# A change to a kernel

A Trainium2 kernel in raw Bass. Each change is traced through the code before it is run; then its result is given, and at the end why.

## The inputs

From the reference program:

~~~python
D_MODEL = 1024
BATCH = 1
SEQ = 512
DEPTH = 1
ATTN_HEADS = 8
ATTN_HEAD_DIM = 64
ATTN_WIDTH = ATTN_HEADS * ATTN_HEAD_DIM
KV_RANK = 256
IDX_HEADS = 8
IDX_DIM = 64
TOPK_MAX = 256
ATTN_QBLOCK = 64
N_BUCKETS = 32
MAX_DISTANCE = 128
SSM_HEADS = 16
SSM_HEAD_DIM = 64
SSM_INNER = SSM_HEADS * SSM_HEAD_DIM
SSM_GROUPS = 2
SSM_STATE = 128
CONV_WIDTH = 4
CONV_CH = SSM_INNER + 2 * SSM_GROUPS * SSM_STATE
SSD_CHUNK = 128
N_EXPERTS = 32
TOP_K = 4
D_EXPERT = D_MODEL
SWIGLU_LIMIT = 7.0
SWIGLU_ALPHA = 1.702
MOE_BLOCK = 128
EPS = 1e-6
SPLIT_SIZES = (ATTN_WIDTH, KV_RANK, IDX_HEADS * IDX_DIM, IDX_DIM, IDX_HEADS, SSM_INNER, CONV_CH, SSM_HEADS, 2 * D_MODEL)
D_IN = sum(SPLIT_SIZES)
DEPTH_2 = 2
N_MIXERS = 2
RMS_EPS = 1e-6
LN_EPS = 1e-5
CHUNK = 128
A_WIDTH = 2 * D_MODEL
A_GROUPS = 8
A_GROUP_DIM = A_WIDTH // A_GROUPS
B_WIDTH = 3 * D_MODEL // 2
B_HEADS = 12
B_HEAD_DIM = B_WIDTH // B_HEADS
RG_C = 8.0
N_A_LAYERS = (DEPTH_2 + 1) // 2
N_B_LAYERS = DEPTH_2 // 2
def setup_inputs(seed=0):
    out = dict(first_inputs(seed))
    for name, value in second_inputs(seed + 1).items():
        if name != "x":
            out[name + "_2"] = value
    return out
def setup_inputs(seed=0):
    import zlib
    import numpy as np
    out = dict(_drawn_inputs(seed))
    spreads = {}
    factors = {'rel_bias': 2.952,
     'kv_norm': 8.0,
     'q_norm': 8.0,
     'k_norm': 8.0,
     'idx_k_ln_w': 8.0,
     'idx_k_ln_b': 8.0,
     'conv_b': 5.358,
     'd_skip': 19.211,
     'ssm_norm': 3.635,
     'b_router': 4.434,
     'b_gu': 8.0,
     'b_dn': 8.0,
     'a_ln_w_2': 4.409,
     'a_ln_b_2': 25.623,
     'a_b_s_2': 3.338,
     'b_gate_a_b_2': 64.0,
     'b_gate_x_b_2': 31.614}
    for name, (base, spread) in spreads.items():
        noise = np.random.default_rng([zlib.crc32(name.encode()), seed]).standard_normal(out[name].shape)
        drawn = base * np.exp(spread * noise) if base else spread * noise
        out[name] = __import__('jax').numpy.asarray(drawn.astype(out[name].dtype))
    for name, factor in factors.items():
        out[name] = (out[name] * factor).astype(out[name].dtype)
    return out
~~~

## The kernel

This version passes the check below. Parts that the changes do not touch are left out, as marked.

~~~python
import math
from contextlib import ExitStack
import numpy as np
import concourse.bass as bass
from concourse import mybir
from concourse.alu_op_type import AluOpType as ALU
F32, F32R, I32, BF16 = mybir.dt.float32, mybir.dt.float32r, mybir.dt.int32, mybir.dt.bfloat16
ACT, AX = mybir.ActivationFunctionType, mybir.AxisListType
P = 128
T = 512
TT = T // P
D = 1024
DK = D // P
H, HD = 8, 64
TOPK = 128
# ... lines 16 to 18 left out
CT = 12
E, EK = 32, 4
# ... lines 21 to 25 left out
NEG = -1.0e30
# ... lines 27 to 36 left out
for _name, _n in [("c", 8), ("b_ada", 48), ("norm_mix", 8), ("norm_ffn", 8), ("kv_norm", 2), ("conv_w", 48),
# ... lines 38 to 41 left out
    VEC[_name] = (sum(n for _, n in VEC.values()), _n)
NVEC = sum(n for _, n in VEC.values())
CON = {}
for _name, _n in [("ident", P), ("ones", P), ("heads", P), ("tri", P), ("after", P), ("before", P),
                  ("causal", T), ("slot", P), ("flip", P), ("ebase", E), ("eone", E), ("tok", 2), ("two", E), ("bucket", T + P)]:
    CON[_name] = (sum(n for _, n in CON.values()), _n)
NCON = sum(n for _, n in CON.values())
def shape_constants():
# ... lines 50 to 60 left out
    put("causal", np.where(np.arange(T)[None] <= k[:, None] + T - P, 0.0, NEG))
# ... lines 62 to 76 left out
    def up(self):
        self.n += 1
        return self.sem, 1
    def now(self):
        return self.sem, self.n
# ... lines 82 to 89 left out
    def take(self, *shape, dt=None):
        n = int(np.prod(shape[1:]))
        words = n if dt is not BF16 else (n + 1) // 2
        v = self.view[0:shape[0], self.at:self.at + words]
        self.at += (words + 7) // 8 * 8
        assert self.at <= self.words, self.at
        if dt is not None:
            v = v.bitcast(dt)
        if len(shape) == 3:
            v = v.rearrange("p (a b) -> p a b", a=shape[1])
        elif len(shape) == 4:
            v = v.rearrange("p (a b c) -> p a b c", a=shape[1], b=shape[2])
        return v
# ... lines 103 to 112 left out
def upto(steps, n=None):
    while n is None or n > 0:
        if next(steps, upto) is upto:
            return
        n = n if n is None else n - 1
# ... lines 118 to 122 left out
cond x_turn xT sq sq_mm rs_v rs_y ada mod_mm mod h_raw h
row_mm row dense kv_raw kv raw qn ki_mm up_mm k_raw v ki_mean kn ki qi wi_mm wi
flip bias_d bias_a qk qk_done neg_max exp prob prob_turn prob_copy av o_copy score relu score_done pad conv
# ... lines 126 to 134 left out
def build(nc, io, out):
    stack = ExitStack()
    with stack:
        def sb(name, shape, dt=F32, where=stack):
            return where.enter_context(nc.sbuf_tensor(name, shape, dt))
        S = {name: stack.enter_context(nc.semaphore(name)) for name in SIGNALS}
        dstep, astep, pstep = Tally(S["dve_step"]), Tally(S["act_step"]), Tally(S["pool_step"])
# ... lines 142 to 147 left out
        sq = sb("sq", [P, 2, T])
# ... lines 149 to 166 left out
        def C(name, rows=P, lo=0, n=None):
            a, w = CON[name]
            return con[0:rows, a + lo:a + lo + (n or w)]
        ident, ones, heads, tri, after_mask = C("ident"), C("ones"), C("heads"), C("tri"), C("after")
        bias_dram = nc.dram_tensor("bias_rows", (H, T + P), F32).ap()
# ... lines 172 to 192 left out
        dense_free = ([(S["kv_raw"], j + 1) for j in range(2)] + [(S["raw"], j + 1) for j in range(4)] +
                      [(S["qi"], j + 1) for j in range(4)] + [(S["pad"], j + 1) for j in range(CT)] +
# ... lines 195 to 277 left out
        for i in range(len(chunks)):
# ... lines 279 to 282 left out
            elif i < n_dense:
                slot = (i - n_early - sum(a < i for a in ada_chunks)) % LATE_RING
# ... lines 285 to 327 left out
        def act_square(act, n, x):
            if n >= 2:
                act.wait_ge(S["sq_mm"], n - 1)
            act.activation(sq[:, n % 2, :], x, ACT.Square).then_inc(S["sq"], 1)
        def pe_square(pe, n, left, bank, start=True, stop=True):
            pe.wait_ge(S["sq"], n + 1)
            pe.matmul(bank[:, :], left, sq[:, n % 2, :], start=start, stop=stop).then_inc(S["sq_mm"], 1)
# ... lines 335 to 355 left out
        def dense_steps(pe, w, arrived, c, pairs, step, ready=None):
# ... lines 357 to 363 left out
            for k in range(k_tiles):
# ... lines 365 to 369 left out
                if (k + 1) % step == 0:
                    yield
        def pe_dense(pe, name, j, c, pairs, ready=None):
            w, arrived = chunk(name, j)
            upto(dense_steps(pe, w, arrived, c, pairs, DK, ready))
        def h_tile(k):
            return hT[:, k, :]
        room = Room(work, ROOM - 2 * SLOT - TT * D - 512)
# ... lines 378 to 493 left out
        room = Room(work)
        oT = room.take(P, 4, T)
        yT = room.take(P, 8, T)
        wi_dt = room.take(P, TT, 24)
# ... lines 498 to 514 left out
        def pe_projections(pe):
            w, arrived = chunk("kv")
            kv_tiles = [dense_steps(pe, w, arrived, j, h_tile, 2, S["h"]) for j in range(2)]
            for i in range(4):
# ... lines 519 to 521 left out
                for j in range(2):
                    upto(kv_tiles[j], 1)
            for steps in kv_tiles:
                upto(steps)
            pe.wait_ge(S["rel_in"], 16)
            for i, (lo, n) in enumerate(((0, T), (T, P))):
                pe.matmul(psum[2 + i][0:8, 0:n], rel, C("bucket", NB, lo, n), start=True, stop=True).then_inc(S["row_mm"], 1)
# ... lines 529 to 558 left out
                pe_dense(pe, "qi", j // 2, j % 2, h_tile)
                if j == 0:
                    pe_head_square(pe, RS["ki"], SQ["ki"])
                pe_head_square(pe, RS["k"] + j, SQ["k"] + j)
            pe.wait_ge(S["v"], 3)
            for t in range(TT):
                ins = mm(pe, psum[3][:, 24 * t:24 * t + 24],
                         [(hT[:, k, t * P:(t + 1) * P], narrow[:, k, 128:152]) for k in range(DK)])
            ins.then_inc(S["wi_mm"], 1)
        def pe_head_square(pe, i, n):
            pe.wait_ge(S["rs_v"], i - 1)
            pe_square(pe, n, heads, psum[i % 2])
        def act_projections(act):
            for j in range(2):
                act.wait_ge(S["dense"], DENSE["kv"] + j + 1)
                act.activation(kvT[:, j, :], psum[6 + (DENSE["kv"] + j) % 2][:, :], ACT.Copy, scale=1.0
                               ).then_inc(S["kv_raw"], 1)
            act_bias_out(act)
            act.wait_ge(S["kv_raw"], 2)
            for j in range(2):
                act_square(act, SQ["kv"] + j, kvT[:, j, :])
            for j in range(4):
                act.wait_ge(S["dense"], DENSE["q"] + j + 1)
                if j == 3:
                    act.wait_ge(S["qn"], 1)
                act.activation(rawT[:, j % 3, :], psum[6 + (DENSE["q"] + j) % 2][:, :], ACT.Copy, scale=1.0
                               ).then_inc(S["raw"], 1)
                act_rsqrt(act, RS["kv"] + j)
                act.wait_ge(S["raw"], j + 1)
                act_square(act, SQ["q"] + j, rawT[:, j % 3, :])
            act.wait_ge(S["ki_mm"], 1)
            act.wait_ge(S["qn"], 2)
            act.activation(rawT[:, 1, :], psum[2][:, :], ACT.Copy, scale=1.0).then_inc(S["raw"], 1)
            act_rsqrt(act, RS["q"] + 3)
            for c in range(4):
                act.wait_ge(S["up_mm"], c + 1)
                act.activation(kT[:, c, :], psum[3 + c % 2][:, :], ACT.Copy, scale=1.0).then_inc(S["k_raw"], 1)
            for j in range(4):
                act.wait_ge(S["dense"], DENSE["qi"] + j + 1)
                act.activation(qiT[:, j, :], psum[6 + (DENSE["qi"] + j) % 2][:, :], ACT.Copy, scale=HD ** -0.5
                               ).then_inc(S["qi"], 1)
                if j == 0:
                    act.wait_ge(*S_ki_centred)
                    act_square(act, SQ["ki"], rawT[:, 1, :])
                    act.wait_ge(S["k_raw"], 4)
                act_square(act, SQ["k"] + j, kT[:, j, :])
                act_rsqrt(act, RS["ki"] + j)
            act_rsqrt(act, RS["k"] + 3)
        S_ki_centred = (S["ki"], 1)
        def dve_projections(dve):
            for i, (lo, n) in enumerate(((0, T), (T, P))):
                dve.wait_ge(S["row_mm"], i + 1)
                dve.tensor_copy(bias_row[:, lo:lo + n], psum[2 + i][0:8, 0:n]).then_inc(S["row"], 1)
            dve.tensor_scalar(gains[:, 0:1], V("q_norm"), HD ** -0.5, None, ALU.mult).then_inc(*dstep.up())
            y = dve_rsqrt(dve, RS["kv"], SQ["kv"] + 2, psum[RS["kv"] % 2][:, :], 256, EPS)
            for j in range(2):
                dve.scalar_tensor_tensor(out=kvT[:, j, :], in0=kvT[:, j, :], scalar=V("kv_norm", j), in1=y,
                                         op0=ALU.mult, op1=ALU.mult).then_inc(S["kv"], 1)
            for j in range(4):
                y = dve_rsqrt(dve, RS["q"] + j, SQ["q"] + j + 1, psum[(RS["q"] + j) % 2][:, :], HD, EPS)
                dve.scalar_tensor_tensor(out=qT[:, j, :], in0=rawT[:, j % 3, :], scalar=gains[:, 0:1], in1=y,
                                         op0=ALU.mult, op1=ALU.mult).then_inc(S["qn"], 1)
            for t in range(TT):
                dve.wait_ge(S["up_mm"], 5 + t)
                dve.tensor_copy(v_tok[:, t, :], psum[3 + t % 2][:, :]).then_inc(S["v"], 1)
            dve.wait_ge(S["ki_mean"], 1)
            dve.scalar_tensor_tensor(out=rawT[:, 1, :], in0=psum[2][:, :], scalar=-1.0 / HD, in1=rawT[:, 1, :],
                                     op0=ALU.mult, op1=ALU.add).then_inc(S["ki"], 1)
            y = dve_rsqrt(dve, RS["ki"], SQ["ki"] + 1, psum[RS["ki"] % 2][:, :], HD, EPS)
            dve.tensor_tensor(kiT, rawT[:, 1, :], y, ALU.mult).then_inc(*dstep.up())
            dve.wait_ge(*dstep.now())
            dve.tensor_scalar(kiT, kiT, V("idx_k_ln_w"), V("idx_k_ln_b"), ALU.mult, ALU.add).then_inc(S["ki"], 1)
            for j in range(4):
                y = dve_rsqrt(dve, RS["k"] + j, SQ["k"] + j + 1, psum[(RS["k"] + j) % 2][:, :], HD, EPS)
                dve.scalar_tensor_tensor(out=kT[:, j, :], in0=kT[:, j, :], scalar=V("k_norm"), in1=y,
                                         op0=ALU.mult, op1=ALU.mult).then_inc(S["kn"], 1)
            dve.wait_ge(S["wi_mm"], 1)
            dve.tensor_copy(wi_dt.rearrange(FLAT), psum[3][:, 0:96]).then_inc(*dstep.up())
            dve.wait_ge(*dstep.now())
            dve.tensor_scalar(wi_dt[:, :, 0:8], wi_dt[:, :, 0:8], H ** -0.5, None, ALU.mult).then_inc(S["wi"], 1)
# ... lines 639 to 645 stand in the diff
        prob_t_buf = [room.take(P, T) for _ in range(2)]
        stats = room.take(P, TT * H, 3)
        units = [(t, h) for t in range(TT) for h in range(H)]
        def act_bias_out(act):
            act.wait_ge(S["row"], 2)
            act.dma_start(bias_dram[:, :], bias_row).then_inc(S["bias_out"], 16)
        def act_bias_in(act):
            row = bias_dram[0:1, 0:1]
            src = bass.AP(row.tensor, row.offset, [[1, P], [T + P, H], [1, T]])
            act.wait_ge(S["wi_mm"], 1)
            act.wait_ge(S["kn"], 4)
            act.wait_ge(S["bias_out"], 16)
            act.dma_start(bias, src).then_inc(S["bias_in"], 16)
        def half_of(h):
            return slice((h % 2) * 64, (h % 2) * 64 + 64)
        def channels(tile):
            return yT[:, tile, :] if tile < 8 else bcT[:, tile - 8, :]
        def pe_conv_steps(pe):
# ... lines 664 to 675 stand in the diff
                    pe.wait_ge(S["relu"], i - 1)
                pe.matmul(psum[i % 2][:, 0:width], qiT[half_of(h), h // 2, t * P:(t + 1) * P], kiT[half_of(h), 0:width],
                          start=True, stop=True).then_inc(S["score"], 1)
                yield
        def pe_query_key(pe, u):
            t, h = units[u]
            width = (t + 1) * P
            if u >= 2:
                pe.wait_ge(S["qk_done"], u - 1)
            pe.matmul(psum[3 + u % 2][:, 0:width], qT[half_of(h), h // 2, t * P:(t + 1) * P],
                      kT[half_of(h), h // 2, 0:width], start=True, stop=True).then_inc(S["qk"], 1)
        def pe_turn_probs(pe, u):
            t, h = units[u]
            pe.wait_ge(S["prob"], u + 1)
            if u:
                pe.wait_ge(S["prob_copy"], u)
            turn(pe, psum[2], [logit_buf[u % 3][:, s * P:(s + 1) * P] for s in range(t + 1)], ident
                 ).then_inc(S["prob_turn"], 1)
        def pe_values(pe, u):
            t, h = units[u]
            pe.wait_ge(S["prob_copy"], u + 1)
            if h == 0 and t:
                pe.wait_ge(S["o_copy"], t)
            mm(pe, psum[5][half_of(h), (h // 2) * P:(h // 2 + 1) * P],
               [(v_tok[:, s, h * HD:(h + 1) * HD], prob_t_buf[u % 2][:, s * P:(s + 1) * P]) for s in range(t + 1)]
               ).then_inc(S["av"], 1)
        def pe_attention(pe):
            convolution = pe_conv_steps(pe)
            upto(convolution, 8)
            pe.wait_ge(S["bias_in"], 16)
            pe.wait_ge(S["wi"], 1)
            for h in range(H):
                if h >= 5:
                    pe.wait_ge(S["bias_d" if h % 2 else "bias_a"], (h - 5) // 2 + 1)
                pe.matmul(psum[h % 5][:, :], C("flip"), bias[:, h, :], start=True, stop=True).then_inc(S["flip"], 1)
# ... lines 711 to 732 stand in the diff
                act.wait_ge(S["wi"], 1)
            else:
# ... lines 735 to 746 stand in the diff
                act.activation(sq[:, i % 2, 0:width], psum[i % 2][:, 0:width], ACT.Relu).then_inc(S["relu"], 1)
                yield
        def act_turned_probs(act, u):
            t, h = units[u]
            width = (t + 1) * P
            act.wait_ge(S["prob_turn"], u + 1)
            if u >= 2:
                act.wait_ge(S["av"], u - 1)
            act.activation(prob_t_buf[u % 2][:, 0:width], psum[2][:, 0:width], ACT.Copy, scale=1.0
                           ).then_inc(S["prob_copy"], 1)
        def act_attention(act):
            for tile in range(2):
                act_pad(act, tile)
# ... lines 760 to 766 stand in the diff
                    act.wait_ge(S["av"], H * (t + 1))
                    act.activation(oT[:, :, t * P:(t + 1) * P], psum[5][:, :].rearrange("p (a b) -> p a b", a=4),
                                   ACT.Copy, scale=1.0).then_inc(S["o_copy"], 1)
                while padded_tiles < conv_done(u):
                    act_pad(act, padded_tiles)
                    padded_tiles += 1
                if u < len(units):
                    t, h = units[u]
                    width = (t + 1) * P
# ... lines 776 to 784 stand in the diff
            pv, o = padded[tile % 2], channels(tile)
            dve.wait_ge(S["pad"], tile + 1)
            dve.tensor_scalar(o, pv[:, 0:T], V("conv_w", tile), None, ALU.mult).then_inc(*dstep.up())
            for tap in range(1, 4):
                dve.wait_ge(*dstep.now())
                dve.scalar_tensor_tensor(out=o, in0=pv[:, tap:tap + T], scalar=V("conv_w", tap * CT + tile), in1=o,
                                         op0=ALU.mult, op1=ALU.add
                                         ).then_inc(*(dstep.up() if tap < 3 else (S["conv"], 1)))
        def dve_threshold(dve, src, k, kth, cap_a, cap_b, o, count):
            dve.wait_ge(*dstep.now())
            dve.tensor_scalar(o, src, kth, None, ALU.is_gt, ALU.add, accum_out=count[:, 0:1]).then_inc(*dstep.up())
            dve.wait_ge(*dstep.now())
            dve.tensor_scalar(count[:, 1:2], count[:, 0:1], -1.0, float(k), ALU.mult, ALU.add).then_inc(*dstep.up())
            dve.tensor_scalar(cap_a, src, kth, None, ALU.is_equal).then_inc(*dstep.up())
            dve.wait_ge(*dstep.now())
            dve.tensor_tensor_scan(cap_b, cap_a, cap_a, 0.0, ALU.add, ALU.bypass).then_inc(*dstep.up())
            dve.wait_ge(*dstep.now())
            dve.scalar_tensor_tensor(out=cap_b, in0=cap_b, scalar=count[:, 1:2], in1=cap_a, op0=ALU.is_le, op1=ALU.mult
                                     ).then_inc(*dstep.up())
            dve.wait_ge(*dstep.now())
# ... lines 805 to 824 stand in the diff
                    dve.wait_ge(S["score_done"], i)
# ... lines 826 to 846 stand in the diff
            lw, st = logit_buf[u % 3][:, 0:width], stats[:, u, :]
            dve.wait_ge(S["qk"], u + 1)
            if u >= 3:
                dve.wait_ge(S["prob_turn"], u - 2)
            dve.tensor_tensor(lw, psum[3 + u % 2][:, 0:width], bias[:, h, T - width:T], ALU.add).then_inc(S["qk_done"], 1)
            dve.wait_ge(S["qk_done"], u + 1)
            dve.wait_ge(dstep.sem, kept_at[t])
            dve.tensor_tensor_reduce(out=lw, in0=lw, in1=keep_buf[t % 2][:, 0:width], scale=1.0, scalar=-3.0e38,
                                     op0=ALU.add, op1=ALU.max, accum_out=st[:, 0:1]).then_inc(*dstep.up())
            dve.wait_ge(*dstep.now())
            dve.tensor_scalar(st[:, 0:1], st[:, 0:1], -1.0, None, ALU.mult).then_inc(S["neg_max"], 1)
        def dve_probs(dve, u):
            t, h = units[u]
            lw, st = logit_buf[u % 3][:, 0:(t + 1) * P], stats[:, u, :]
            dve.wait_ge(S["exp"], u + 1)
            dve.reciprocal(st[:, 2:3], st[:, 1:2]).then_inc(*dstep.up())
            dve.wait_ge(*dstep.now())
            dve.tensor_scalar(lw, lw, st[:, 2:3], None, ALU.mult).then_inc(S["prob"], 1)
        def dve_attention(dve):
# ... lines 866 to 872 stand in the diff
            for h in range(0, H, 2):
                dve.wait_ge(S["flip"], h + 1)
# ... lines 875 to 897 stand in the diff
        dt = room.take(P, TT, SH)
        dA = room.take(P, TT, SH)
        a_neg = room.take(P, SH)
        sp_tmp = [room.take(P, TT, SH) for _ in range(4)]
        dec = room.take(P, SH)
        x_dt, x_end = room.take(P, D), room.take(P, D)
        cb = room.take(P, 2, P)
        state = room.take(P, D)
        zT = room.take(P, DK, T)
        chunk_at = room.at
        spread = room.take(P, SH, P)
        lmat = room.take(P, SH, P)
        grow = room.take(P, SH, P)
        ssd_free = []
        for c in range(TT):
            ssd_free += [(S["cb"], c + 1), (S["dec"], c + 1)]
            ssd_free += [(S["lexp"], 4 * c + q + 1) for q in range(4)] + [(S["gexp"], 4 * c + q + 1) for q in range(4)]
            ssd_free += [(S["y"], 2 * c + q + 1) for q in range(2)]
            if c < TT - 1:
                ssd_free += [(S["state"], 2 * c + g + 1) for g in range(SG)]
        ssd_at = [0]
        Z_STEPS = (2, 4, 4)
        def ssd_bank(pe):
            i = ssd_at[0]
            ssd_at[0] += 1
            if i >= 5:
                pe.wait_ge(*ssd_free[i - 5])
            return psum[i % 5]
        SSD_USE = {}
        for c in range(TT):
            for name, n in (("cb", 1), ("dec", 1), ("lexp", 4), ("gexp", 4), ("y", 2), ("state", 2 if c < TT - 1 else 0)):
                for q in range(n):
                    SSD_USE[name, c, q] = len(SSD_USE) % 5
        def dve_softplus_tail(dve, o, x, tmp):
            ax, u, s, z = tmp
            dve.tensor_scalar(ax, u, 2.0, None, ALU.add).then_inc(*dstep.up())
            dve.wait_ge(*dstep.now())
            dve.reciprocal(ax, ax).then_inc(*dstep.up())
            dve.wait_ge(*dstep.now())
            dve.tensor_tensor(s, u, ax, ALU.mult).then_inc(*dstep.up())
            dve.wait_ge(*dstep.now())
            dve.tensor_tensor(z, s, s, ALU.mult).then_inc(*dstep.up())
            dve.wait_ge(*dstep.now())
            dve.tensor_scalar(u, z, 1.0 / 17, None, ALU.mult).then_inc(*dstep.up())
            for d in (15, 13, 11, 9, 7, 5, 3):
                dve.wait_ge(*dstep.now())
                dve.scalar_tensor_tensor(out=u, in0=u, scalar=1.0 / d, in1=z, op0=ALU.add, op1=ALU.mult).then_inc(*dstep.up())
            dve.wait_ge(*dstep.now())
            dve.scalar_tensor_tensor(out=u, in0=u, scalar=1.0, in1=s, op0=ALU.add, op1=ALU.mult).then_inc(*dstep.up())
            dve.tensor_scalar(ax, x, 0.0, None, ALU.max).then_inc(*dstep.up())
            dve.wait_ge(*dstep.now())
            dve.scalar_tensor_tensor(out=o, in0=u, scalar=2.0, in1=ax, op0=ALU.mult, op1=ALU.add).then_inc(*dstep.up())
            dve.wait_ge(*dstep.now())
        def pe_ssd(pe):
            z_steps = pe_z_steps(pe)
            for t in range(TT):
                for i, j in enumerate((0, 4, 8)):
                    n = min(4, 10 - j)
                    g = 3 * t + i
                    if g < 5:
                        pe.wait_ge(S["o_copy"], TT)
                    elif (g - 5) % 3 == 1:
                        pe.wait_ge(S["tok_d"], (g - 5) // 3 + 1)
                    else:
                        pe.wait_ge(S["tok_a"], 2 * ((g - 5) // 3) + (1 if (g - 5) % 3 == 0 else 2))
                    pe.wait_ge(S["xbc"], min(10, j + n))
                    turn(pe, psum[g % 5], [channels(j + q)[:, t * P:(t + 1) * P] for q in range(n)], ident
                         ).then_inc(S["tok_turn"], 1)
            pe.wait_ge(S["tok_a"], 2 * TT)
            pe.wait_ge(S["tok_d"], TT)
            pe.wait_ge(S["xbc"], CT)
            pe.wait_ge(S["dt"], 2)
            for c in range(TT):
                here = slice(c * P, (c + 1) * P)
                bank = ssd_bank(pe)
                for g in range(SG):
                    ins = pe.matmul(bank[:, g * P:(g + 1) * P], bcT[:, g, here], bcT[:, 2 + g, here], start=True, stop=True)
                ins.then_inc(S["cb_mm"], 1)
                bank = ssd_bank(pe)
                pe.matmul(bank[:, 0:SH], after_mask, dA[:, c, :], start=True, stop=True).then_inc(S["dec_mm"], 1)
                upto(z_steps, Z_STEPS[0])
# ... lines 979 to 984 left out
                upto(z_steps, Z_STEPS[1])
# ... lines 986 to 1005 left out
                upto(z_steps, Z_STEPS[2])
            upto(z_steps)
        def pe_z_steps(pe):
            for tile in range(DK):
                w, arrived = chunk("z", tile // 2)
                yield from dense_steps(pe, w, arrived, tile % 2, h_tile, 2)
# ... lines 1012 to 1018 left out
        def act_ssd(act):
            for tile in range(CT):
# ... lines 1021 to 1035 left out
            for c in range(TT):
# ... lines 1037 to 1040 left out
                act_z(act, z_at, z_done(sum(Z_STEPS) * c + Z_STEPS[0]))
                z_at = z_done(sum(Z_STEPS) * c + Z_STEPS[0])
# ... lines 1043 to 1051 left out
                act_z(act, z_at, z_done(sum(Z_STEPS) * (c + 1)))
                z_at = z_done(sum(Z_STEPS) * (c + 1))
# ... lines 1054 to 1057 left out
        def dve_ssd(dve):
            dtb = V("dt_bias", 0, SH).unsqueeze(1).to_broadcast([P, TT, SH])
            dve.wait_ge(S["prob_turn"], len(units))
            dve.wait_ge(S["av"], len(units))
            dve.tensor_tensor(dt, wi_dt[:, :, 8:24], dtb, ALU.add).then_inc(S["dt"], 1)
# ... lines 1063 to 1128 left out
        room = Room(work, chunk_at)
# ... lines 1130 to 1160 left out
        def dve_h_lower(dve):
            dve.wait_ge(S["dense"], DENSE["z"] + DK)
            for k in range(DK):
                dve.wait_ge(*h_up.at(k + 1))
                dve.tensor_tensor(hT_lo[:, k, :], hT[:, k, :], hT_hi[:, k, :].bitcast(F32), ALU.subtract
# ... lines 1166 to 1177 left out
        def dve_mix_lower(dve, m):
# ... lines 1179 to 1182 left out
            for i in range(n):
                dve.wait_ge(*mix_up.at(first + i + 1))
                dve.tensor_tensor(low[:, 4 * i:4 * i + 4, :], w[:, 4 * i:4 * i + 4, :],
                                  mix_w_hi[(first + i) % 4].bitcast(F32), ALU.subtract).then_inc(mix_low.sem, 1)
# ... lines 1187 to 1276 left out
        def dve_mixed_lower(dve, tile):
            dve.wait_ge(*mixed_up.at(tile + 1))
            dve.tensor_tensor(mixedT_lo[:, tile, :], mixedT[:, tile, :], mixedT_hi[:, tile, :].bitcast(F32), ALU.subtract
                              ).then_inc(mixed_low.sem, 1)
        def dve_branch_lower(dve, lo, hi):
            for tile in range(lo, hi):
                dve.wait_ge(*y_up.at(tile + 1))
                dve.tensor_tensor(yT_lo[:, tile, :], yT[:, tile, :], yT_hi[:, tile, :].bitcast(F32), ALU.subtract
                                  ).then_inc(y_low.sem, 1)
        def dve_branch_squares(dve, n):
            g, i = divmod(n, 4)
            dve.wait_ge(S["sq"], SQ["ssd"] + n + 1)
            now = sq[:, (SQ["ssd"] + n) % 2, :]
# ... lines 1290 to 1294 left out
        def dve_mix(dve):
            for tile in range(4):
                dve.wait_ge(*o_up.at(tile + 1))
                dve.tensor_tensor(oT_lo[:, tile, :], oT[:, tile, :], oT_hi[:, tile, :].bitcast(F32), ALU.subtract
# ... lines 1299 to 1364 left out
        room = Room(work)
# ... lines 1366 to 1387 left out
        room = Room(work, after_route)
# ... lines 1389 to 1416 left out
        def dve_router_rows(dve):
# ... lines 1418 to 1422 left out
            dve.tensor_copy(counters[:, 0, :], C("before")).then_inc(S["sh_dup"], 1)
            dve.tensor_copy(counters[:, 1, :], ones).then_inc(S["sh_dup"], 1)
            for t in range(TT):
                dve.tensor_copy(tok_v[:, t, 0:1], C("tok", P, 0, 1)).then_inc(S["slot"], 1)
                dve.tensor_scalar(tok_v[:, t, 1:2], C("tok", P, 1, 1), float(t * P), None, ALU.mult).then_inc(S["slot"], 1)
# ... lines 1428 to 1445 left out
        def pe_router_sums(pe):
            pe.wait_ge(S["sq_mm"], SQ["x1"] + DK - 1)
            pe.wait_ge(S["sq"], SQ["x1"] + DK)
            for t in range(TT):
                here = slice(t * P, (t + 1) * P)
                ins = mm(pe, psum[5][:, t:t + 1], [(sum_sq[:, here], ones[:, 0:1]),
                                                   (sq[:, (SQ["x1"] + DK - 1) % 2, here], ones[:, 0:1])])
# ... lines 1453 to 1457 left out
        def dve_sum_squares(dve, k):
            n = SQ["x1"] + k
            dve.wait_ge(S["sq"], n + 1)
            if k == 0:
                dve.tensor_copy(sum_sq[:, :], sq[:, n % 2, :]).then_inc(S["sq_mm"], 1)
            else:
                dve.wait_ge(S["sq_mm"], n)
                dve.tensor_tensor(sum_sq[:, :], sum_sq[:, :], sq[:, n % 2, :], ALU.add).then_inc(S["sq_mm"], 1)
# ... lines 1466 to 1524 left out
        def dve_top_experts(dve):
            kth, best = (best_r[:, :, i:i + 1].to_broadcast([P, TT, E]) for i in (EK - 1, 0))
# ... lines 1527 to 1545 left out
            dve.tensor_tensor(gate_e, logits, best, ALU.subtract).then_inc(S["top_sub"], 1)
        def dve_gates(dve):
# ... lines 1548 to 1555 left out
            dve.tensor_tensor(row_of, place, C("ebase").unsqueeze(1).to_broadcast([P, TT, E]), ALU.add).then_inc(*dstep.up())
# ... lines 1557 to 1565 left out
            dve.tensor_tensor(gate_3[:, :, 2 * E:3 * E], gate_1, gate_3[:, :, 0:E].bitcast(F32), ALU.subtract
# ... lines 1567 to 1712 left out
        def up_parts(e, lo, hi):
            for i in range(lo, hi):
# ... lines 1715 to 1717 left out
                yield up_half(e, k, half), arrived, w[:, 0, cols], lower_chunk(f"up{e}", k)[:, 0, cols]
        def down_parts(e, lo, hi):
            for i in range(lo, hi):
                w, arrived = chunk(f"down{e}", i // 2)
                yield down_half(e, i // 2, i % 2), arrived, w[:, i % 2, :], lower_chunk(f"down{e}", i // 2)[:, i % 2, :]
# ... lines 1723 to 1728 left out
        def dve_lower(dve, halves):
            for h, _, w, w_lo in halves:
                dve.wait_ge(S["e_hi"], h + 1)
                dve.tensor_tensor(w_lo, w, e_w_hi[h % E_HALVES].bitcast(F32), ALU.subtract).then_inc(S["e_lo"], 1)
# ... lines 1733 to 1744 left out
        def dve_turned_tokens(dve, e):
            if e >= 2:
                dve.wait_ge(S["up_done"], e - 1)
            for q in range(2):
# ... lines 1749 to 1751 left out
                dve.tensor_tensor(xeT_lo[e % 2][:, here, :].rearrange(FLAT), psum[TURN["xe", 2 * e + q]][:, n * P:],
                                  xeT_hi[e % 2][:, here, :].rearrange(FLAT).bitcast(F32), ALU.subtract).then_inc(S["xeT"], 1)
# ... lines 1754 to 1760 left out
        def dve_turned_acted(dve, e):
            for q in range(2):
                dve.wait_ge(S["aT_hi"], 2 * e + q + 1)
                dve.tensor_tensor(aT_lo[:, 4 * q:4 * q + 4, :].rearrange(FLAT), psum[TURN["a", 2 * e + q]][:, :],
                                  aT[:, 4 * q:4 * q + 4, :].rearrange(FLAT).bitcast(F32), ALU.subtract).then_inc(S["aT"], 1)
# ... lines 1766 to 1827 left out
        def dve_pick(dve, e):
            if e >= 2:
                dve.wait_ge(S["pick_mm"], e - 1)
            for t in range(TT):
                dve.tensor_scalar(pick[e % 2][:, t, :], C("slot"), place[:, t, e:e + 1], None, ALU.is_equal
# ... lines 1833 to 1840 left out
        def dve_select(dve, e):
            if e >= 2:
                dve.wait_ge(S["up_done"], e - 1)
            dve.tensor_copy(sel[e % 2], C("two", 2 * E, e, 1).to_broadcast([2 * E, P])).then_inc(S["sel"], 1)
# ... lines 1845 to 1856 left out
        def dve_rows(dve, t):
# ... lines 1858 to 1864 left out
            dve.tensor_scalar(rows_i[:, t, :], br, 1.0, 0.0, ALU.subtract, ALU.max).then_inc(S["rows"], 1)
# ... lines 1866 to 1880 left out
        def dve_experts(dve):
# ... lines 1882 to 1885 left out
            dve.tensor_tensor(b_dn_3[E:2 * E, :], b_dn_raw[E:2 * E, :], b_dn_3[E:2 * E, :].bitcast(F32), ALU.subtract
# ... lines 1887 to 1890 left out
            for e in range(E):
# ... lines 1892 to 1899 left out
                if e == 0:
# ... lines 1901 to 1905 left out
                    dve.tensor_tensor(b_w[E:2 * E, :], b_raw[E:2 * E, :], b_w[E:2 * E, :].bitcast(F32), ALU.subtract
# ... lines 1907 to 1971 left out
        room = Room(work, after_acted)
# ... lines 1973 to 1991 left out
        over_dve, over_act, over_pe, over_pool = (Again(S[n], v) for n, v in (
            ("dense", DENSE["out"] + DK), ("score_done", 24), ("qk_done", 32), ("up_mm", 8)))
# ... lines 1994 to 2089 left out
        def dve_over_list(dve):
# ... lines 2091 to 2098 left out
            dve.tensor_tensor(base, incl, over_count, ALU.subtract).then_inc(*ostep.up())
            for j in range(OB):
# ... lines 2101 to 2105 left out
                for dst, src in [(over_e[:, j:j + 1], C("eone")), (over_b[:, j:j + 1], base)] + [
# ... lines 2107 to 2127 left out
        def dve_over(dve):
            dve_over_list(dve)
            for j in range(OB):
# ... lines 2131 to 2134 left out
                for t in range(TT):
                    dve.tensor_scalar(over_pick[:, t, :], C("slot"), over_place[:, j, t:t + 1], None, ALU.is_equal
# ... lines 2137 to 2165 left out
            for t in range(TT):
# ... lines 2167 to 2174 left out
                dve.tensor_scalar(over_rows[:, t, :], br, 1.0, 0.0, ALU.subtract, ALU.max).then_inc(*ostep.up())
# ... lines 2176 to 2211 left out
        u_in, sil, sp_mm, spat, ug, y_hi, y_lo, x3 = (Again(S[n], v) for n, v in (
            ("prob_turn", 32), ("prob_copy", 32), ("av", 32), ("score", 24), ("relu", 24), ("lexp", 16), ("gexp", 16), ("zs", 8)))
# ... lines 2214 to 2232 left out
        room = Room(late_work)
# ... lines 2234 to 2249 left out
        room = Room(late_work)
# ... lines 2251 to 2262 left out
        room = Room(uT[:, :, :].rearrange(FLAT))
# ... lines 2264 to 2301 left out
        def dve_split(dve, i):
# ... lines 2303 to 2305 left out
            for half in range(2):
                (hi, lo), kh, n = split_parts(i, half)
                dve.wait_ge(*w_hi_in.at(2 * i + half + 1))
                dve.tensor_tensor(lo, w[:, kh * half:kh * half + kh, :].rearrange(FLAT), hi.bitcast(F32), ALU.subtract
# ... lines 2310 to 2323 left out
        def act_normalise_split(act, base):
            for k in range(DK):
                act.wait_ge(*hs.at(k + 1))
                act.activation(h_hi[:, k, :], sq[:, k % 2, :], ACT.Copy).then_inc(hs_hi.sem, 1)
        def dve_normalise_split(dve, gain, j, y, base):
            for k in range(DK + 1):
                if k < DK:
# ... lines 2331 to 2333 left out
                    dve.scalar_tensor_tensor(out=sq[:, k % 2, :], in0=xT[:, k, :], scalar=V(gain, j + k), in1=y,
                                             op0=ALU.mult, op1=ALU.mult).then_inc(hs.sem, 1)
                if k:
                    dve.wait_ge(*hs_hi.at(base + k))
                    dve.tensor_tensor(h_lo[:, k - 1, :], sq[:, (k - 1) % 2, :], h_hi[:, k - 1, :].bitcast(F32), ALU.subtract
# ... lines 2339 to 2402 left out
        def act_gmlp(act):
# ... lines 2404 to 2424 left out
            for n in range(16):
# ... lines 2426 to 2430 left out
                if n < 2 * TT and n % 2 == 0:
                    act.wait_ge(*vc.at(t + 1))
                    for q in range(4):
                        if 4 * t + q >= 2:
                            act.wait_ge(*vsq.at(4 * t + q - 1))
                        act.activation(sq[:, q % 2, :], gv_tok[:, t, q * 512:(q + 1) * 512], ACT.Square,
# ... lines 2437 to 2455 left out
        def dve_layer_norm_steps(dve):
            for t in range(TT):
# ... lines 2458 to 2463 left out
                dve.tensor_scalar(vt, vt, stat[:, t, 0:1], None, ALU.subtract).then_inc(vc.sem, 1)
                yield
# ... lines 2466 to 2475 left out
                yield
            dve.wait_ge(S["ln_in"], 32)
            for t in range(TT):
                dve.tensor_tensor(gv_tok[:, t, :], gv_tok[:, t, :], ln_row, ALU.add).then_inc(v_out.sem, 1)
                yield
        def dve_gmlp(dve):
            dve_add_picked(dve, 0)
            dve_split(dve, V0)
            for k in range(DK + 1):
# ... lines 2485 to 2488 left out
                if k:
                    dve.wait_ge(*hs_hi.at(k))
                    dve.scalar_tensor_tensor(out=h_lo[:, k - 1, :], in0=xT[:, k - 1, :], scalar=V("norm_w_2", k - 1),
                                             in1=h_hi[:, k - 1, :].bitcast(F32), op0=ALU.mult, op1=ALU.subtract
# ... lines 2493 to 2496 left out
            for i in range(2):
                dve.wait_ge(*ws_turn.at(i + 1))
                dve.tensor_tensor(w_sT[:, 4 * i:4 * i + 4, :], late("ws", i)[:, :].rearrange("p (a b) -> p a b", a=4),
                                  C("tri").unsqueeze(1).to_broadcast([P, 4, P]), ALU.mult).then_inc(ws.sem, 1)
            norming = dve_layer_norm_steps(dve)
            for n in range(16):
# ... lines 2503 to 2506 left out
                upto(norming, 1)
            upto(norming)
# ... lines 2509 to 2525 left out
            for k in range(AW // P):
                dve.wait_ge(*y_hi.at(k + 1))
                dve.tensor_tensor(u_lo[:, k, :], uT[:, k, :], h_parts[k // DK][:, k % DK, :].bitcast(F32), ALU.subtract
# ... lines 2529 to 2595 left out
        def act_rglru(act):
# ... lines 2597 to 2655 left out
            for t in range(TT):
                for m in (2 * t, 2 * t + 1):
                    act.wait_ge(*x4.at(m + 1))
                    act.activation(sq[:, m % 2, :], psum[m][:, :], ACT.Square, accum_out=square_sum[:, m:m + 1]).then_inc(last_sq.sem, 1)
# ... lines 2660 to 2772 left out
        def dve_last_lower(dve, lo, hi):
            for k in range(lo, hi):
                dve.wait_ge(*yb_hi.at(k + 1))
                dve.tensor_tensor(yb_low[:, k, :], ybT[:, k, :], h_parts[k // DK][:, k % DK, :].bitcast(F32), ALU.subtract
# ... lines 2777 to 2859 left out
~~~

## The check

Each version is built for the chip and then run in the instruction-level simulator with its race detector on. The run must end, and the outputs must be finite and agree with the reference within bounds. A version can fail by a data race, a semaphore race, a deadlock, NaN or inf, wrong values, a read of memory that it has not written, or a refusal by the build. The simulator fills memory that was never written with NaN and refuses most reads of bytes that still belong to an earlier tile.

## Change 1, to the kernel above

~~~diff
--- before.py
+++ after.py
@@ -639,7 +639,11 @@
         room = Room(work, kvT_at)
         bias = room.take(P, H, T)
         keep_buf = [room.take(P, T) for _ in range(2)]
-        score, sel_a, sel_b = (room.take(P, T) for _ in range(3))
+        score_buf, sel_a = [room.take(P, T) for _ in range(2)], room.take(P, T)
+        def score_steps(u):
+            return 4 if u < 2 else 2 if u < 4 else 1 if u < 2 * H else 0
+        def choice_steps(u):
+            return 0 if u < 2 else 6 if u < H else 4 if u < 3 * H else 0
         best = room.take(P, 8)
         count = room.take(P, 2)
         logit_buf = [room.take(P, T) for _ in range(3)]
@@ -664,12 +668,10 @@
             for tile in range(CT):
                 w, arrived = chunk("conv", tile // 2)
                 yield from dense_steps(pe, w, arrived, tile % 2, h_tile, 2)
-        def pe_choose_steps(pe, t):
-            if t == 0 or t == TT:
-                return
-            width = (t + 1) * P
-            for h in range(H):
-                i = (t - 1) * H + h
+        def pe_score_steps(pe):
+            for i in range((TT - 1) * H):
+                t, h = 1 + i // H, i % H
+                width = (t + 1) * P
                 if i == 0:
                     pe.wait_ge(S["ki"], 2)
                 if i >= 2:
@@ -711,22 +713,21 @@
             pe.wait_ge(S["bias_d"], 4)
             pe.wait_ge(S["bias_a"], 4)
             pe_query_key(pe, 0)
+            scores = pe_score_steps(pe)
             for u in range(len(units) + 2):
                 if u + 1 < len(units):
                     pe_query_key(pe, u + 1)
                 if u >= 2:
                     pe_values(pe, u - 2)
-                upto(convolution, 1 + u % 2)
-                if u < len(units):
-                    t, h = units[u]
-                    if h == 0:
-                        choosing = pe_choose_steps(pe, t + 1)
-                    upto(choosing, 4)
+                upto(convolution, conv_steps(u))
+                upto(scores, score_steps(u))
                 if 0 <= u - 1 < len(units):
                     pe_turn_probs(pe, u - 1)
             upto(convolution)
+        def conv_steps(u):
+            return 2 if u % 3 == 2 else 1
         def conv_done(u):
-            return min(CT, (8 + sum(1 + v % 2 for v in range(u + 1))) // 4)
+            return min(CT, (8 + sum(conv_steps(v) for v in range(u + 1))) // 4)
         def act_pad(act, tile):
             act.wait_ge(S["dense"], DENSE["conv"] + tile + 1)
             if tile < 2:
@@ -735,12 +736,9 @@
                 act.wait_ge(S["conv"], tile - 1)
             act.activation(padded[tile % 2][:, 3:], psum[6 + (DENSE["conv"] + tile) % 2][:, :], ACT.Copy, scale=1.0
                            ).then_inc(S["pad"], 1)
-        def act_choose_steps(act, t):
-            if t == 0 or t == TT:
-                return
-            width = (t + 1) * P
-            for h in range(H):
-                i = (t - 1) * H + h
+        def act_score_steps(act):
+            for i in range((TT - 1) * H):
+                width = (2 + i // H) * P
                 act.wait_ge(S["score"], i + 1)
                 if i >= 2:
                     act.wait_ge(S["score_done"], i - 1)
@@ -760,7 +758,7 @@
             for h in range(1, H, 2):
                 act.wait_ge(S["flip"], h + 1)
                 act.activation(bias[:, h, :], psum[h % 5][:, :], ACT.Copy, scale=1.0).then_inc(S["bias_a"], 1)
-            padded_tiles = 2
+            padded_tiles, scores = 2, act_score_steps(act)
             for u in range(len(units) + 2):
                 if u >= 2 and units[u - 2][1] == H - 1:
                     t = units[u - 2][0]
@@ -776,9 +774,7 @@
                     lw, st = logit_buf[u % 3][:, 0:width], stats[:, u, :]
                     act.wait_ge(S["neg_max"], u + 1)
                     act.activation(lw, lw, ACT.Exp, bias=st[:, 0:1], accum_out=st[:, 1:2]).then_inc(S["exp"], 1)
-                    if h == 0:
-                        choosing = act_choose_steps(act, t + 1)
-                    upto(choosing, 4)
+                    upto(scores, score_steps(u))
                 if 0 <= u - 1 < len(units):
                     act_turned_probs(act, u - 1)
         def dve_convolve(dve, tile):
@@ -805,20 +801,12 @@
             dve.tensor_tensor(o, o, cap_b, ALU.add).then_inc(*dstep.up())
             dve.wait_ge(*dstep.now())
         kept_at = {}
-        def dve_choose_steps(dve, t):
-            if t == TT:
-                return
-            width = (t + 1) * P
-            keep, causal = keep_buf[t % 2][:, 0:width], C("causal", P, T - width, width)
-            if t == 0:
-                dve.tensor_copy(keep, causal).then_inc(*dstep.up())
-                kept_at[0] = dstep.n
-                return
-            sc, cap_a, cap_b = (v[:, 0:width] for v in (score, sel_a, sel_b))
-            for h in range(H):
-                i = (t - 1) * H + h
+        def dve_score_steps(dve):
+            for i in range((TT - 1) * H):
+                t, h = 1 + i // H, i % H
+                width = (t + 1) * P
                 dve.wait_ge(S["relu"], i + 1)
-                rv, w = sq[:, i % 2, 0:width], wi_dt[:, t, h:h + 1]
+                sc, rv, w = score_buf[t % 2][:, 0:width], sq[:, i % 2, 0:width], wi_dt[:, t, h:h + 1]
                 if h == 0:
                     dve.tensor_scalar(sc, rv, w, None, ALU.mult).then_inc(S["score_done"], 1)
                 else:
@@ -826,21 +814,30 @@
                     dve.scalar_tensor_tensor(out=sc, in0=rv, scalar=w, in1=sc, op0=ALU.mult, op1=ALU.add
                                              ).then_inc(S["score_done"], 1)
                 yield
-            dve.wait_ge(S["score_done"], t * H)
-            dve.tensor_tensor(sc, sc, causal, ALU.add).then_inc(*dstep.up())
-            cur = sc
-            for r in range(TOPK // 8):
-                dve.wait_ge(*dstep.now())
-                dve.max(best, cur).then_inc(*dstep.up())
+        def dve_keep_causal(dve):
+            dve.tensor_copy(keep_buf[0][:, 0:P], C("causal", P, T - P, P)).then_inc(*dstep.up())
+            kept_at[0] = dstep.n
+        def dve_choose_steps(dve):
+            for t in range(1, TT):
+                width = (t + 1) * P
+                keep, causal = keep_buf[t % 2][:, 0:width], C("causal", P, T - width, width)
+                sc, cap_a = score_buf[t % 2][:, 0:width], sel_a[:, 0:width]
+                dve.wait_ge(S["score_done"], t * H)
+                dve.tensor_tensor(sc, sc, causal, ALU.add).then_inc(*dstep.up())
+                cur = sc
+                for r in range(TOPK // 8):
+                    dve.wait_ge(*dstep.now())
+                    dve.max(best, cur).then_inc(*dstep.up())
+                    yield
+                    if r < TOPK // 8 - 1:
+                        dve.wait_ge(*dstep.now())
+                        dve.match_replace(cap_a, best, cur, -3.0e38).then_inc(*dstep.up())
+                        cur = cap_a
+                        yield
+                dve_threshold(dve, sc, TOPK, best[:, 7:8], cap_a, sc, keep, count)
+                dve.tensor_scalar(keep, keep, 1.0, -NEG, ALU.subtract, ALU.mult).then_inc(*dstep.up())
+                kept_at[t] = dstep.n
                 yield
-                if r < TOPK // 8 - 1:
-                    dve.wait_ge(*dstep.now())
-                    dve.match_replace(cap_a, best, cur, -3.0e38).then_inc(*dstep.up())
-                    cur = cap_a
-                    yield
-            dve_threshold(dve, sc, TOPK, best[:, 7:8], cap_a, cap_b, keep, count)
-            dve.tensor_scalar(keep, keep, 1.0, -NEG, ALU.subtract, ALU.mult).then_inc(*dstep.up())
-            kept_at[t] = dstep.n
         def dve_exponents(dve, u):
             t, h = units[u]
             width = (t + 1) * P
@@ -866,7 +863,7 @@
             for pv in padded:
                 dve.memset(pv[:, 0:3], 0.0).then_inc(*dstep.up())
             dve.wait_ge(S["bias_out"], 16)
-            upto(dve_choose_steps(dve, 0))
+            dve_keep_causal(dve)
             dve.wait_ge(*dstep.now())
             for tile in range(2):
                 dve_convolve(dve, tile)
@@ -875,23 +872,18 @@
                 dve.tensor_copy(bias[:, h, :], psum[h % 5][:, :]).then_inc(S["bias_d"], 1)
             dve.wait_ge(S["bias_d"], 4)
             dve.wait_ge(S["bias_a"], 4)
-            convolved = 2
+            convolved, scores, choosing = 2, dve_score_steps(dve), dve_choose_steps(dve)
             for u in range(len(units) + 2):
                 if u < len(units):
-                    t, h = units[u]
-                    if h == 0:
-                        if t:
-                            upto(choosing)
-                        choosing = dve_choose_steps(dve, t + 1)
                     dve_exponents(dve, u)
-                    upto(choosing, 1 if h < 2 else 3)
+                upto(choosing, choice_steps(u) // 2)
                 if 0 <= u - 1 < len(units):
                     dve_probs(dve, u - 1)
                 while convolved < conv_done(u):
                     dve_convolve(dve, convolved)
                     convolved += 1
-                if u < len(units):
-                    upto(choosing, 2 if h < 2 else 4)
+                upto(scores, score_steps(u))
+                upto(choosing, choice_steps(u) - choice_steps(u) // 2)
         room = Room(work, after_conv)
         xs_tok = room.take(P, TT, D)
         bm_tok = room.take(P, TT, 2 * SN)
~~~

### Trace

1. Hunks in order, facts only.
 - Room: `score`, `sel_a`, `sel_b` become `score_buf` (two [P, T]) plus `sel_a`; `score_steps(u)` and `choice_steps(u)` are new.
 - PE: `pe_choose_steps` becomes one generator `pe_score_steps` of 24 steps (banks 0/1, semaphores `relu` and `score`).
 - `pe_attention`: conv quota is now `conv_steps(u)`, and scores run at `score_steps(u)`; `conv_done` follows.
 - ACT: `act_score_steps`, 24 steps, writes `sq[:, i % 2]`, waits on `score` and `score_done`, increments `relu`; runs after `exp`.
 - DVE: the old generator splits into `dve_score_steps` (increments `score_done`), `dve_keep_causal`, and `dve_choose_steps` over t=1..3 (`best`, `sel_a`, `score_buf`, `keep_buf`). `dve_threshold` now gets `sc` as `cap_b`.
 - `dve_attention`: per u, exponents, half of choice, probs, convolution, scores, rest of choice.

2. Space. Before: three [P, T] tiles. After: 2 + 1 = 3 tiles of the same size. `best`, `count` and `logit_buf` keep their offsets, so no growth.

3. Does the scan's `cap_b = sc` destroy a live source? In `dve_threshold`, `src` is read by the `is_gt` and then by `is_equal` into `cap_a`; after `dve.wait_ge(*dstep.now())` the scan writes `cap_b`. No later line there reads `src`, only `cap_a`, `cap_b`, `count` and `o`. Closed by that wait. All operands are F32 in SBUF, as before.

4. Convolution quota. Per three units: 1+1+2 = 4 steps. `conv_done(0)` = (8+1)//4 = 2, `conv_done(2)` = (8+4)//4 = 3, `conv_done(26)` = (8+36)//4 = 11, `conv_done(29)` = (8+40)//4 = 12. All CT=12 tiles are reached before the end at u=33. PE, ACT and DVE use the same formula.

5. Score quota. u=0,1 give 4 each: 8. u=2,3 give 2 each: 12. u=4..15 give one each: 24 = (TT-1)*H. All three engines use `score_steps`, so i runs the same on each. ACT's call sits under `if u < len(units)`, which is harmless since the quota is 0 from u=16.

6. First trip, u=0, as a cross-engine cycle question. PE issues query-key 0 and 1, one conv step, then scores 0..3; score 2 waits `relu` 1. ACT waits `neg_max` 1, does exp 0, then relu 0 after `score` 1. DVE does exponents 0 (needs `qk` 1), zero choice steps, no conv (`convolved` = 2), then score 0 on `relu` 1. ACT relu 2 waits `score_done` 1, which DVE supplies. It progresses. At u=1 DVE does exponents 1, probs 0 (needs `exp` 1, done), then scores 4..7; PE's `pe_turn_probs(0)` comes after its scores and needs `prob` 1, already issued. No cycle.

7. Choice generator length. TOPK // 8 = 16, so per t there are 16 yields after `dve.max`, 15 after `match_replace`, and one after `kept_at[t]`: 32. Three t: 96. The quota is u=2..7 at 6 = 36, then u=8..23 at 4 = 64, total 100, enough.

8. Is `kept_at[t]` set before its read in `dve_exponents`? t=1 is read at u=8 with 36 steps done, 32 needed. t=2 at u=16: 36+32 = 68 against 64. t=3 at u=24: 100 against 96. `kept_at[0]` is set by `dve_keep_causal`. No missing key.

9. Does each selection start after its scores exist? Selection t begins with `dve.wait_ge(S["score_done"], t * H)`, and `score_done` in these steps is incremented only by DVE's own `dve_score_steps`, so those instructions must stand earlier in DVE's stream.
 t=1: first step at u=2, first half; DVE scores issued by the end of u=1 are 8, the wait is 8. Good.

10. t=2: it starts with choice step 33. Steps before u=7: u=2..6, 5*6 = 30. At u=7, `upto(choosing, choice_steps(u) // 2)` asks for 6//2 = 3 steps: 31 (max r=15), 32 (threshold, `kept_at[1]`), 33 (loop to t=2: wait `score_done` >= 16, causal add, first max). Scores issued by DVE before this point: 4+4+2+2+1+1+1 = 15 through u=6. The 16th belongs to `upto(scores, score_steps(u))` of u=7, which stands after the first choice half, probs and convolution.

11. Could the off-by-one lie in how `upto` counts? `next(steps, upto)` runs once per count; n=3 gives exactly three advances. In `dve_score_steps` each advance issues exactly one op with one increment, then yields; the first advance issues i=0. In `dve_choose_steps` the first advance includes the wait, so step 33 carries the t=2 wait. The count stands: DVE waits for 16 with 15 behind it.

12. Could another engine supply the 16th increment? PE increments `score`, ACT increments `relu`; both only wait around `score_done`. The later reuse `("score_done", 24)` as a base confirms 24 increments from this phase, equal to the 24 DVE steps. The reuse comes much later and cannot pass the stalled DVE. The Trainium skill says the VectorE queue is strict FIFO, so the later score op cannot overtake the wait. DVE stops for ever; PE and ACT then starve on `qk_done`, `neg_max` and `prob`.

13. t=3 shows the same pattern: step 65 falls in u=15's first half (36+7*4 = 64 done) and waits for 24, while 23 are issued. That confirms the shape, though it is never reached.

14. Buffer reuse. `score_buf[1]` is rewritten by i=16 at u=8, after selection t=1 ended at step 32, whose threshold ends with a `dstep` wait. `keep_buf[0]` for t=2 is written near step 64 (u=14), after its last t=0 use at u=7, and `keep_buf[1]` for t=3 near step 96 (u=22), after u=15. No race appears before u=7. PE banks 0/1 for scores follow the `bias_d`/`bias_a` waits, and conv uses 6/7.

15. Weighing. Space, operands, quotas and handoffs before u=7 close. The fault at u=7 is certain on every schedule: VectorE waits for `score_done` 16 ahead of its own 16th increment. The forecast is a deadlock.

Verdict before the run: it deadlocks (chance of passing: 3 in 100).

### Result

The version deadlocked.

~~~text
DeadlockException: Deadlock detected!
simulate(): machine quiescent with 9 timeline(s) still parked — deadlock:
  Core 0: ACT waits for PE, PE waits for ACT.
  The program has branches, so an instruction said to be still to come may never run.
  Core 0: ACT is stuck at I-15518 (EventSemaphore, just before kernel.py:753): prob_turn (Sem155) is 6 and must be >= 7. PE I-522 (Matmult, kernel.py:111) would add 1, but comes 1 instruction after I-521, where PE is stuck; 41 more instructions would add to it.
  Core 0: PE is stuck at I-521 (EventSemaphore, just before kernel.py:111): prob (Sem154) is 6 and must be >= 7. ACT I-19282 (Activation, kernel.py:2428) would add 1, but comes 2423 instructions after I-15518, where ACT is stuck; 41 more instructions would add to it.
  Core 0: PL is stuck at I-26043 (EventSemaphore, just before kernel.py:1926): h_out (Sem108) is 0 and must be >= 64. ACT I-16127 (DMACopy, kernel.py:1475) would add 16, but comes 374 instructions after I-15518, where ACT is stuck; 3 more instructions would add to it.
  Core 0: DVE is stuck at I-20519 (TensorTensor, kernel.py:826): score_done (Sem161) is 15 and must be >= 16. ACT I-18931 (Activation, kernel.py:2072) would add 1, but comes 2236 instructions after I-15518, where ACT is stuck; 88 more instructions would add to it.
  Core 0: SP is stuck at I-26553 (DMACopy, kernel.py:325): d
~~~

## Trying a fix

Step 10 found it: `score_done` is 15 and must be >= 16, with DVE parked on its own wait. `score_steps` gives 15 through u=6, and 23 through u=14. A repair must supply scores 16 and 24 one unit earlier, on all three engines alike, which this shared quota does.

~~~diff
--- before.py
+++ after.py
@@ -642,5 +642,5 @@
         score_buf, sel_a = [room.take(P, T) for _ in range(2)], room.take(P, T)
         def score_steps(u):
-            return 4 if u < 2 else 2 if u < 4 else 1 if u < 2 * H else 0
+            return 4 if u < 2 else 2 if u < 5 else 1 if u < 2 * H - 1 else 0
         def choice_steps(u):
             return 0 if u < 2 else 6 if u < H else 4 if u < 3 * H else 0
~~~

The quotas become 8, then 6, then 10: 24 in all, with 16 behind u=6 and 24 behind u=14, before choice steps 33 and 65. The new risk is that score i=16 rewrites `score_buf[1]` at u=7, but it follows step 33, and selection t=1 ended at step 32 with a `dstep` wait. Score i=8 still follows the wait for 8. No space changes. What remains is a later fault that the deadlock hid. Chance of passing: 88 in 100.

The patched version passed the check.

The pass confirms that all 24 scores and three selections now complete in order; the patched version was not run on a chip. The patch cures the fault and keeps the split generators and both score buffers. It gives up the score slot of u=15, for a second one at u=4. Calling `upto(scores, score_steps(u))` on DVE before the first choice half is another repair, untested. It would leave the quotas as they were, so "must supply scores 16 and 24 one unit earlier" in the try is too strict: they need only stand before choice steps 33 and 65 in DVE's stream. The forecast's "What remains is a later fault" named only a risk; the check found none.

## Why change 1 failed

The deciding rule comes from the code: an in-order stream cannot pass a wait whose missing increment stands later in that same stream. The Trainium skill calls the VectorE queue strict FIFO, so a chip would hang too (not run). Before the change, one generator held the eight scores of a t ahead of that t's selection, so every quota kept the increments in front of the wait.

The trace in hindsight. The forecast was right, and steps 10 to 12 decided it. Two statements in step 12 are false. One is that PE and ACT "both only wait around `score_done`": ACT waits on it, but PE's score steps wait on `relu`. The other is "PE and ACT then starve on `qk_done`, `neg_max` and `prob`". `dve_exponents(dve, 7)` stands before the stall, so `qk_done` and `neg_max` both reach 8. PE starves on `prob` and ACT on `prob_turn`, because `dve_probs(dve, 6)` stands behind the stalled wait. The second fault, in step 13, is absent from the patched version: choice step 65 still falls at u=15, but all 24 scores are issued by u=14. Score i=16 now falls at u=7 instead of the u=8 of step 14, still after selection 1 has ended. The pass also supports steps 3 and 14 on the safety of reusing the score and keep buffers, for the simulator only.

To carry over. When one block is split into two generators advanced by separate quotas on one engine, find the exact call and half in which the consumer reaches its semaphore wait, and count the producer steps issued earlier in that same stream. Enough steps in total does not show that they come in the right order.
